# Rescheduling the intra-chunk scan pieces: earlier loads for the next piece, fewer steps per piece, and gate groups moved around the Fourier-gated projections

A Trainium2 kernel in Tile, reviewed for correctness before it was run.

## The reference

~~~python
import jax, jax.numpy as jnp
from jax import lax
import numpy as np
D_MODEL = 1024
BATCH = 1
SEQ = 128
DEPTH = 1
DEC_BATCH = 1
DEC_SEQ = 1024
PAST_LEN = 128
GRID_W = 64
N_HEADS_A = 8
HEAD_K = 128
HEAD_V = 128
D_A = N_HEADS_A * HEAD_V
N_GROUPS_B = 4
GROUP_B = 128
D_B = N_GROUPS_B * GROUP_B
CHUNK = 32
EPS = 1e-6
SPLITS = (D_A, 2 * D_A, 3 * D_A, 4 * D_A, 5 * D_A, 5 * D_A + D_B, 5 * D_A + 2 * D_B,
          5 * D_A + 2 * D_B + D_MODEL)
D_IN = 5 * D_A + 2 * D_B + 2 * D_MODEL
kernel_name = "hgrn2_fnet_gated_diffusion_step"
def rms_norm(x, w):
    xf = x.astype(jnp.float32)
    y = xf * lax.rsqrt(jnp.mean(xf * xf, axis=-1, keepdims=True) + EPS)
    return (y * w.astype(jnp.float32)).astype(x.dtype)
def layer_lower_bounds(lb_raw):
    p = jax.nn.softmax(lb_raw.astype(jnp.float32), axis=0)
    cs = jnp.cumsum(p, axis=0)
    return cs - cs[0:1]
def grid_pos_embed(length, d):
    rows = length // GRID_W
    r = jnp.repeat(jnp.arange(rows, dtype=jnp.float32), GRID_W)
    col = jnp.tile(jnp.arange(GRID_W, dtype=jnp.float32), rows)
    nf = d // 4
    freqs = 1.0 / (10000.0 ** (jnp.arange(nf, dtype=jnp.float32) / nf))
    def emb(p):
        a = p[:, None] * freqs[None, :]
        return jnp.concatenate([jnp.sin(a), jnp.cos(a)], axis=-1)
    return jnp.concatenate([emb(r), emb(col)], axis=-1)
def hgrn2_chunk_scan(q, log_f, k, v, s0):
    B, L, H, _ = q.shape
    n = L // CHUNK
    def to_chunks(t):
        return t.reshape(B, n, CHUNK, H, t.shape[-1]).transpose(1, 0, 3, 2, 4)
    qc, gc, kc, vc = to_chunks(q), to_chunks(log_f), to_chunks(k), to_chunks(v)
    mask = jnp.tril(jnp.ones((CHUNK, CHUNK), dtype=bool))[:, :, None]
    def step(S, inp):
        qi, gi, ki, vi = inp
        b = jnp.cumsum(gi, axis=-2)
        diff = b[..., :, None, :] - b[..., None, :, :]
        decay = jnp.exp(jnp.where(mask, diff, -jnp.inf))
        att = jnp.einsum('bhtc,bhsc,bhtsc->bhts', qi, ki, decay)
        o = (jnp.einsum('bhts,bhsv->bhtv', att, vi)
             + jnp.einsum('bhtc,bhcv->bhtv', qi * jnp.exp(b), S))
        b_last = b[..., -1:, :]
        S_new = (jnp.exp(b_last[..., 0, :])[..., None] * S
                 + jnp.einsum('bhsc,bhsv->bhcv', ki * jnp.exp(b_last - b), vi))
        return S_new, o
    S_fin, o = lax.scan(step, s0, (qc, gc, kc, vc))
    o = o.transpose(1, 0, 3, 2, 4).reshape(B, L, H, -1)
    return o, S_fin
def forget_gate(fpre, lb):
    lbh = lb.reshape(N_HEADS_A, HEAD_K)
    log_f = jnp.logaddexp(jnp.log(lbh), jnp.log1p(-lbh) + jax.nn.log_sigmoid(fpre))
    return log_f, 1.0 - jnp.exp(log_f)
def mixer(h, lb_f, lb_b, w_in, gnorm_w, w_pa, w_pb, w_o, s0_f, s0_b):
    B, L, _ = h.shape
    proj = h @ w_in
    q, ff, fb, vi, zA, u, zB, gA, gB = jnp.split(proj, SPLITS, axis=-1)
    def heads(t):
        return t.reshape(B, L, N_HEADS_A, -1).astype(jnp.float32)
    qh = jax.nn.silu(heads(q))
    vh = heads(vi)
    logf_f, k_f = forget_gate(heads(ff), lb_f)
    logf_b, k_b = forget_gate(heads(fb), lb_b)
    o_f, S_f = hgrn2_chunk_scan(qh, logf_f, k_f, vh, s0_f.astype(jnp.float32))
    o_b_rev, S_b = hgrn2_chunk_scan(qh[:, ::-1], logf_b[:, ::-1], k_b[:, ::-1], vh[:, ::-1],
                                    s0_b.astype(jnp.float32))
    o = o_f + o_b_rev[:, ::-1]
    o = o * lax.rsqrt(jnp.mean(o * o, axis=-1, keepdims=True) + EPS)
    o = o * gnorm_w.astype(jnp.float32).reshape(N_HEADS_A, HEAD_V)
    yA = (o.reshape(B, L, D_A) * jax.nn.silu(zA.astype(jnp.float32))).astype(h.dtype)
    ug = u.astype(jnp.float32).reshape(B, L, N_GROUPS_B, GROUP_B)
    yF = jnp.fft.fft2(ug, axes=(1, 3), norm='ortho').real.reshape(B, L, D_B)
    yB = (yF * jax.nn.silu(zB.astype(jnp.float32))).astype(h.dtype)
    merged = jax.nn.sigmoid(gA) * (yA @ w_pa) + jax.nn.sigmoid(gB) * (yB @ w_pb)
    return merged @ w_o, S_f, S_b
def setup_inputs(seed: int = 0) -> dict:
    key = jax.random.key(seed)
    ks = jax.random.split(key, 16)
    D = D_MODEL
    f32 = jnp.float32
    return {
        "x_prompt": jax.random.normal(ks[0], (BATCH, SEQ, D), f32),
        "x_sample": jax.random.normal(ks[1], (DEC_BATCH, DEC_SEQ, D), f32),
        "state_hgrn": 0.3 * jax.random.normal(ks[2], (DEC_BATCH, DEPTH, 2, N_HEADS_A, HEAD_K, HEAD_V), f32),
        "c": jax.random.normal(ks[3], (DEC_BATCH, D), f32),
        "c_ctx": jax.random.normal(ks[4], (D,), f32),
        "norm_w": 1.0 + 0.01 * jax.random.normal(ks[5], (DEPTH, D), f32),
        "w_ada": 0.5 * D ** -0.5 * jax.random.normal(ks[6], (DEPTH, D, 3 * D), f32),
        "b_ada": 0.02 * jax.random.normal(ks[7], (DEPTH, 3 * D), f32),
        "w_in": D ** -0.5 * jax.random.normal(ks[8], (DEPTH, D, D_IN), f32),
        "lb_raw": 0.5 * jax.random.normal(ks[9], (DEPTH, 2, D_A), f32),
        "gnorm_w": 1.0 + 0.01 * jax.random.normal(ks[10], (DEPTH, D_A), f32),
        "w_pa": D_A ** -0.5 * jax.random.normal(ks[11], (DEPTH, D_A, D), f32),
        "w_pb": D_B ** -0.5 * jax.random.normal(ks[12], (DEPTH, D_B, D), f32),
        "w_o": D ** -0.5 * jax.random.normal(ks[13], (DEPTH, D, D), f32),
        "final_norm_w": 1.0 + 0.01 * jax.random.normal(ks[14], (D,), f32),
    }
def reference(x_prompt, x_sample, state_hgrn, c, c_ctx, norm_w, w_ada, b_ada, w_in, lb_raw,
              gnorm_w, w_pa, w_pb, w_o, final_norm_w):
    D = D_MODEL
    lbs = layer_lower_bounds(lb_raw)
    xp = x_prompt
    xs = x_sample + grid_pos_embed(x_sample.shape[1], D).astype(x_sample.dtype)[None]
    Bp = xp.shape[0]
    zero_state = jnp.zeros((Bp, N_HEADS_A, HEAD_K, HEAD_V), jnp.float32)
    ctx_states = []
    for l in range(DEPTH):
        mod_p = jax.nn.silu(c_ctx) @ w_ada[l] + b_ada[l]
        sh_p, sc_p, gt_p = mod_p[:D], mod_p[D:2 * D], mod_p[2 * D:]
        hp = rms_norm(xp, norm_w[l]) * (1.0 + sc_p) + sh_p
        out_p, sf, sb = mixer(hp, lbs[l, 0], lbs[l, 1], w_in[l], gnorm_w[l], w_pa[l], w_pb[l],
                              w_o[l], zero_state, zero_state)
        xp = xp + gt_p * out_p
        ctx_states.append(jnp.stack([sf, sb], axis=1).astype(x_prompt.dtype))
        mod_s = jax.nn.silu(c) @ w_ada[l] + b_ada[l]
        sh_s, sc_s, gt_s = mod_s[:, None, :D], mod_s[:, None, D:2 * D], mod_s[:, None, 2 * D:]
        hs = rms_norm(xs, norm_w[l]) * (1.0 + sc_s) + sh_s
        out_s, _, _ = mixer(hs, lbs[l, 0], lbs[l, 1], w_in[l], gnorm_w[l], w_pa[l], w_pb[l],
                            w_o[l], state_hgrn[:, l, 0], state_hgrn[:, l, 1])
        xs = xs + gt_s * out_s
    y_prompt = rms_norm(xp, final_norm_w)
    y_sample = rms_norm(xs, final_norm_w)
    new_state = jnp.stack(ctx_states, axis=1)
    return (y_prompt, y_sample, new_state)
_drawn_inputs = setup_inputs
def setup_inputs(seed=0):
    import zlib
    import numpy as np
    out = dict(_drawn_inputs(seed))
    spreads = {}
    factors = {'state_hgrn': 200.0, 'norm_w': 16.872, 'gnorm_w': 200.0, 'final_norm_w': 179.858}
    for name, (base, spread) in spreads.items():
        noise = np.random.default_rng([zlib.crc32(name.encode()), seed]).standard_normal(out[name].shape)
        drawn = base * np.exp(spread * noise) if base else spread * noise
        out[name] = __import__('jax').numpy.asarray(drawn.astype(out[name].dtype))
    for name, factor in factors.items():
        out[name] = (out[name] * factor).astype(out[name].dtype)
    return out
~~~

## The kernel before

This version passed the check below.

Parts that the change does not touch are left out, as marked.

~~~python
from contextlib import ExitStack, contextmanager
from itertools import chain, cycle
import numpy as np
import concourse.bass as bass
import concourse.tile as tile
from concourse import mybir
from concourse._compat import with_exitstack
from concourse.masks import make_identity
F32 = mybir.dt.float32
F32R = mybir.dt.float32r
I32 = mybir.dt.int32
AF = mybir.ActivationFunctionType
ALU = mybir.AluOpType
PSUM = bass.MemoryType.PSUM
P = 128
D = 1024
KT = D // P
LC = 128
LS = 1024
T = LC + LS
NCH = T // P
TW = 384
NT = T // TW
NH = 8
NG = 4
DEPTH = 1
GRID_W = 64
ROWS = LS // GRID_W
EPS = 1e-6
LEVELS = (1, 2, 4, 8, 16)
LATE_V = (2, 3)
LATER = 60
AHEAD = 4
STEP = 6
LATE_GT = -10
POOL_ADD = (4, 4, 5)
DVE_MUL = ()
DVE_LO = (6,)
DVE_W = ()
DVE_2 = (4, 7)
SUMS = (0, 0, 0)
WARM2 = (0, 0, 0, 0, 1, 0)
WARM = (0, 0, 2, 1, 2, 2)
STARTUP = "X0 X1 X2 A0 E0 A1 A2 A3 S0 S1 M0 H0 J0 W0 Q0 R0 S2 M1 J1 I0 W1 H1 Q1 T0 R1 M2 H2 J2 W2 Q2 I1 R2 T1 M3 J3 I2 W3 H3 Q3 R3 T2 M4 H4 J4 I3 Q4 R4 T3 M5 H5 J5 I4 Q5 R5 T4 M6 H6 I5 J6 Q6 R6 T5 M7 H7 J7 Q7 I6 R7 T6 I7 T7"
PRODUCTS = (1, 5, 6, 2, 7, 4, 3)
EARLY = (1, 2, 4)
GATES = 4
LATE = (8, 16)
GRAN = 8
PIECES = ((0, 640), (640, T))
PATTERN = (['VEVVEVVEVVEVV', 'VEVLVVLEVVLVVLEVVLVVLELFLF'] + 6 * ['EYLFYLEYLFLEFFFLEFLFLF'] +
           ['YLFYLFYLFLFFFLFLFLF', 'YFYFYFFF'])
HW = T // 2
W0 = 1280
FA = 2 * T // GRAN
SW = HW // 2
H1W = 640
def view(ap, off, dims):
    return bass.AP(ap.tensor, ap.offset + off, [list(ap.ap[0])] + [list(d) for d in dims])
@with_exitstack
def diffusion_step(ctx: ExitStack, tc: tile.TileContext, xT, x_tok, w_pr, w_v, w_ada, w_ada_gt,
                   w_pab, w_o, state, vecs, b_gt, fnorm, pos_c, pos_row_t, pos_col_t, masks_i, mask_d, chan_dft, ctx_dft,
                   seq_dft, sign_row, y, new_state):
    nc = tc.nc
    def pool(name, bufs, **kw):
        return tc.tile_pool(name=name, bufs=bufs, reuse_waits="tile", **kw)
    const = ctx.enter_context(pool("const", 1))
    dram = ctx.enter_context(tc.tile_pool(name="dram", bufs=1, space=bass.MemoryType.DRAM))
    banks = {}
    def open_psum(**bufs):
        stack = ExitStack()
        for tag, n in bufs.items():
# ... lines 73 to 75 left out
    v_dr = dram.tile([NH, P, NCH, P], F32, name="v_dr")
    ya_dr = dram.tile([NH, P, T], F32, name="ya_dr")
    yb_dr = dram.tile([NG, P, T], F32, name="yb_dr")
    q_dr = dram.tile([NH, P, T], F32, name="q_dr")
    kk_dr = dram.tile([NH, P, 2, T], F32, name="kk_dr")
    qq_dr = dram.tile([NH, P, 2, T], F32, name="qq_dr")
    fa_dr = dram.tile([NH, P, 2 * T // GRAN + NCH * 32], F32, name="fa_dr")
    f_dr = dram.tile([NH, P, 2, T], F32, name="f_dr")
    gz_dr = dram.tile([NH, P, T], F32, name="gz_dr")
    u_dr = dram.tile([NG, P, T], F32, name="u_dr")
    yf_dr = dram.tile([NG, P, T], F32, name="yf_dr")
    pa_dr = dram.tile([KT, P, T], F32, name="pa_dr")
    pb_dr = dram.tile([KT, P, T], F32, name="pb_dr")
    gt_dr = dram.tile([2, D], F32, name="gt_dr")
    g_dr = dram.tile([2, KT, P, T], F32, name="g_dr")
    @contextmanager
    def later(n):
        p = tc.cur_priority
        tc.cur_priority = p + n
        yield
        tc.cur_priority = p + 1
    def dense_ps():
        return banks["d"].tile([P, 512], F32, tag="d", name="d_ps")
    def scan_ps(tag="s"):
        return banks[tag].tile([P, 512], F32, tag=tag, name=tag + "_ps")
    ident = const.tile([P, P], F32, name="ident")
    make_identity(nc, ident)
    ones = const.tile([P, P], F32, name="ones")
    nc.vector.memset(ones, 1.0)
    eps = const.tile([P, 1], F32, name="eps")
    nc.vector.memset(eps, EPS)
    small = const.tile([P, 64], F32, name="small")
# ... lines 108 to 110 left out
    pos = const.tile([P, 2 + 4 * (ROWS + GRID_W)], F32, name="pos")
# ... lines 112 to 115 left out
    m_i = const.tile([P, len(LEVELS), 32], I32, name="m_i")
    m_d = const.tile([P, 32], F32, name="m_d")
    lb = const.tile([P, 16], F32, name="lb")
    omlb = const.tile([P, 16], F32, name="omlb")
    lbw = const.tile([P, 4, 16], F32, name="lbw")
# ... lines 121 to 128 left out
    sc = const.tile([P, KT, 2], F32, name="sc")
    nc.scalar.activation(sc, cv, AF.Sigmoid)
    nc.vector.tensor_tensor(out=sc, in0=sc, in1=cv, op=ALU.mult)
    b1 = const.tile([P, 8], F32, name="b1")
    nc.vector.tensor_scalar(out=b1, in0=b_col[:, 8:16], scalar1=1.0, scalar2=None, op0=ALU.add)
    std0 = const.tile([P, 1], F32, name="std0")
# ... lines 135 to 142 left out
    h1 = [[(ha if k < 4 else hb).tile([P, H1W], F32R, name=f"h1{p}{k}") for p in "hl"] for k in range(KT)]
    h2 = [[(b12 if k < 4 else hb).tile([P, HW], F32R, name=f"h2{p}{k}") for p in "hl"] for k in range(KT)]
# ... lines 145 to 147 left out
    def load_w(src, n_kt, width, pool, raws=1, eng=nc.gpsimd, sfx="", bufs=None):
        raw = pool.tile([P, n_kt, width], F32, tag="wr", name="w_raw", bufs=raws)
        nc.sync.dma_start(raw, src)
        return split_w(raw, n_kt, width, pool, eng, sfx, bufs)
    def split_w(raw, n_kt, width, pool, eng=nc.gpsimd, sfx="", bufs=None):
        hi = pool.tile([P, n_kt, width], F32R, tag="wh" + sfx, name="w_hi", bufs=bufs)
        nc.scalar.copy(hi, raw)
        lo = pool.tile([P, n_kt, width], F32R, tag="wl" + sfx, name="w_lo", bufs=bufs)
        eng.tensor_tensor(out=lo, in0=raw, in1=hi.bitcast(F32), op=ALU.subtract)
        return hi, lo
    last_pe = []
    def queued(ins):
        if last_pe:
            tc.add_manual_dep(ins.ins, last_pe.pop().name,
# ... lines 162 to 168 left out
    def mm3(out, pairs, mm=nc.tensor.matmul, first=True, last=True, **kw):
        n = len(pairs)
        for i, (sh, sl_, mh, ml) in enumerate(pairs):
            mm(out, lhsT=sh, rhs=mh, start=first and i == 0, stop=False, **kw)
            mm(out, lhsT=sh, rhs=ml, start=False, stop=False, **kw)
            mm(out, lhsT=sl_, rhs=mh, start=False, stop=last and i == n - 1, **kw)
    with pool("st", 1, side="right") as st, pool("st2", 2, side="right") as st2:
        sc32 = st.tile([P, KT, 32], F32, name="sc32")
# ... lines 177 to 182 left out
        xs = [st.tile([P, KT, TW], F32, name=f"xs{t}") for t in range(NT)]
        rstd = st.tile([P, T], F32, name="rstd")
        WAB = 4
        last_ada = []
        def load_ada(k):
            wa = st2.tile([P, KT, 2 * P], F32, tag="wa", name="wa", bufs=WAB)
            last_ada.append(nc.sync.dma_start(wa, w_ada[k]))
            return wa
        def statistics(t):
# ... lines 192 to 194 left out
            if mode == 0:
                ssum = st2.tile([P, TW], F32, name="ssum")
            for half in range(2):
# ... lines 198 to 205 left out
                if half:
                    sq = vb.tile([P, KT, 2 * P], F32, tag=("wh", "wl", "wh")[t], name="sq2").rearrange("p k n -> p (k n)")
                    sq = sq[:, :4 * TW].rearrange("p (k t) -> p k t", t=TW)
                else:
                    sq = st2.tile([P, 4, TW], F32, name="sq", bufs=1)
# ... lines 211 to 227 left out
            rs = st2.tile([P, 3], F32, name="rs")
# ... lines 229 to 238 left out
            dg = st2.tile([P, 3, P], F32, name="dg", bufs=1)
# ... lines 240 to 242 left out
            nc.tensor.matmul(rb, lhsT=ones, rhs=dg, start=True, stop=True)
            nc.scalar.copy(rstd[:, t * TW:(t + 1) * TW], rb)
        def modulation(k, wa):
            mod = scan_ps()
            gemv(mod, wa, 2 * P)
            md = st2.tile([P, 2 * P], F32, name="md", bufs=1)
            nc.scalar.copy(md, mod[:, :2 * P])
            mc = mod[:, 2 * P:]
            for i in range(2):
                nc.tensor.matmul(mc[:, 2 * i:2 * i + 2], lhsT=md[:, i * P:(i + 1) * P], rhs=sl[:, 0:2], start=True, stop=True)
            ab = st.tile([P, 4], F32, tag=f"ab{k}", name="ab")
# ... lines 254 to 263 left out
        def normalise(k, t, ab):
            o = t * TW
            xk = xs[t][:, k, :]
            if t == 2 and k not in DVE_2:
                hi, lo = h_at(k, o, T)
                (nc.vector if k in DVE_MUL else nc.gpsimd).tensor_tensor(out=xk, in0=xk, in1=rstd[:, o:], op=ALU.mult)
                nc.scalar.activation(xk, xk, AF.Identity, bias=ab[:, 3:4], scale=ab[:, 1:2])
                nc.scalar.copy(hi, xk)
                (nc.vector if k in DVE_LO else nc.gpsimd).tensor_tensor(out=lo, in0=xk, in1=hi.bitcast(F32), op=ALU.subtract)
                return
# ... lines 274 to 283 left out
        def gate0(k, a, b):
            for i in range(2):
# ... lines 286 to 290 left out
                if k == KT - 1:
                    n = -(-(b - a) // SW)
                    w = (b - a) // n
                    for p in range(n):
                        go = va.tile([P, SW], F32, tag="vo", name="go", bufs=2)[:, :w]
# ... lines 296 to 298 left out
        e_raw = vb.tile([P, KT, 2 * P], F32, tag="wr", name="w_raw")
        e_hi, e_lo = (va.tile([P, KT, 2 * P], F32R, tag="w" + x, name="e_" + x) for x in "hl")
        was, abs_ = [], []
        for what in STARTUP.split():
# ... lines 303 to 315 left out
            elif step == "W":
                ks = slice(2 * k, 2 * k + 2)
                nc.scalar.copy(e_hi[:, ks], e_raw[:, ks])
                (nc.vector if k in DVE_W else nc.gpsimd).tensor_tensor(out=e_lo[:, ks], in0=e_raw[:, ks], in1=e_hi[:, ks].bitcast(F32), op=ALU.subtract)
            elif step in "HJI":
# ... lines 321 to 325 left out
        with later(LATER):
            for n in range(4):
                wa = st2.tile([P, KT, 2 * P], F32, tag="wa", name="wa", bufs=4)
                nc.sync.dma_start(wa, w_ada_gt[n])
                bg = st2.tile([P, TW], F32, tag="ssum", name="bg")[0:2, :2 * P]
# ... lines 331 to 333 left out
                md = st2.tile([P, 2 * P], F32, name="md", bufs=1)
                nc.scalar.copy(md, mod[:, :2 * P])
                mr = mod[0:2, 2 * P:]
                nc.tensor.matmul(mr, lhsT=sl[:, 0:2], rhs=md, start=True, stop=True)
                nc.vector.tensor_tensor(out=bg, in0=bg, in1=mr, op=ALU.add)
                nc.sync.dma_start(gt_dr[:, n * 2 * P:(n + 1) * 2 * P], bg)
    def project_v(pr, chunks):
        raw = vb.tile([P, KT, 2 * P], F32, tag="wr", name="w_raw")
        nc.sync.dma_start(raw, w_v[pr])
        hi, lo = split_w(raw, KT, 2 * P, (vb, va)[pr % 2])
        for c in chunks:
            ps = dense_ps()[:, :2 * P]
            mm3(ps, [(*h_at(k, c * P, (c + 1) * P), hi[:, k, :], lo[:, k, :]) for k in range(KT)])
            vo = va.tile([P, SW], F32, tag="vo", name="vo", bufs=2)[:, :2 * P].rearrange("p (h v) -> p h v", h=2)
# ... lines 348 to 350 left out
    for w in (0, 3, 2, 1):
        tp = tstack.enter_context(pool(f"tp{w}", 1, side="right"))
        tm[w] = [[tp.tile([P, HW], F32R, name=f"t{w}{p}{k}") for p in "hl"] for k in range(4)]
    with pool("tg", 1, side="right") as tg:
        for pr in range(NH // 2):
            with tc.issue_after(last_ada[-1].ins):
                project_v(pr, range(5 if pr in LATE_V else 0, NCH))
            for k in ((0,1,2,3), (), (), ())[pr]:
                for j in range(2):
                    js = slice(j * SW, (j + 1) * SW)
                    r = tg.tile([P, 2, 2, SW], F32, name="r")
# ... lines 362 to 366 left out
                    ts = tg.tile([P, 4, SW], F32, name="ts")
                    for w, (x0, x1) in enumerate(((r[:, 0, 1], r[:, 0, 0]), (r[:, 1, 1], ts[:, 0]), (r[:, 1, 1], r[:, 0, 1]),
                                                  (r[:, 1, 0], ts[:, 1]))):
                        nc.vector.tensor_tensor(out=ts[:, w], in0=x0, in1=x1, op=ALU.subtract)
                        hi, lo = tm[w][k]
                        nc.scalar.copy(hi[:, js], ts[:, w])
                        nc.vector.tensor_tensor(out=lo[:, js], in0=ts[:, w], in1=hi[:, js].bitcast(F32), op=ALU.subtract)
    ph1.close()
# ... lines 375 to 381 left out
    def load_head(p, hd, tags=("kk", "qq", "fa")):
        kk, qq = (p.tile([P, 2, T], F32, tag=t, name=t) for t in tags[:2])
        nc.sync.dma_start(kk, kk_dr[hd])
        nc.sync.dma_start(qq, qq_dr[hd])
        fa = p.tile([P, FA + NCH * 32], F32, tag=tags[2], name="fa")
        nc.sync.dma_start(fa, fa_dr[hd])
        return kk, qq, fa[:, :FA], fa[:, FA:].rearrange("p (c t) -> p c t", t=32)
    def flat(x):
        return x.rearrange("p d t -> p (d t)")
    def grow(ff, kk, qq, m, w=T, g=1):
        n, mg, wg = w // (2 * m), m // g, w // g
        dims = [[2 * m, n], [w + m, 2], [1, m]]
        for x, off, step in ((qq, wg + mg, -(wg + mg)), (kk, mg, wg - mg)):
            xv = view(x, 0, dims)
            nc.vector.tensor_tensor(out=xv, in0=xv, in1=view(ff, off, [[2 * mg, n], [step, 2], [0, m]]), op=ALU.mult)
        fv = [view(ff, o, [[wg, 2], [2 * mg, n]]) for o in (0, mg)]
        nc.vector.tensor_tensor(out=fv[0], in0=fv[0], in1=fv[1], op=ALU.mult)
    def halves(x, km, m, w=T):
        nc.scalar.copy(km.rearrange("p (b i m) -> p b i m", i=2, m=m), view(x, 0, [[2 * m, w // (2 * m)], [w + m, 2], [1, m]]))
    def merge(a32, m, ps, n):
        pv = ps[:, :n * 32].rearrange("p (c t) -> p c t", t=32)
# ... lines 403 to 411 left out
    def fourier():
        cu = lp.tile([P, 2, W0], F32, tag="kk", name="cu")
# ... lines 414 to 421 left out
        for g in range(NG):
            nc.sync.dma_start(u, u_dr[g])
            wk = flat(lp.tile([P, 2, W0], F32, tag="qq", name="wk"))
# ... lines 425 to 429 left out
            nc.tensor.matmul(vc[:, :2 * P], lhsT=u[:, :LC], rhs=cd, start=True, stop=True)
            nc.scalar.copy(vcs, vc[:, :2 * P])
            yc = fps()
            for i in range(2):
                nc.tensor.matmul(yc[:, :P], lhsT=vcs[:, i, :], rhs=xd[:, i, :], start=i == 0, stop=i == 1)
            nc.scalar.copy(yf[:, :LC], yc[:, :P])
            ul = u[:, LC:]
            nc.gpsimd.tensor_tensor(out=pm[:, 0, 1:512], in0=ul[:, 1:512], in1=view(u, LC + 1023, [[-1, 511]]), op=ALU.add)
# ... lines 438 to 444 left out
            nc.vector.tensor_copy(fo[:, 3, 0:1], pm[:, 1, 256:257])
            yield
            for f in range(4):
                ps = fps()
                for i in range(2):
                    nc.tensor.matmul(ps[:, i * P:(i + 1) * P], lhsT=fo[:, f, i * P:(i + 1) * P], rhs=cd[:, f // 2, :],
                                     start=True, stop=True)
                nc.scalar.copy(fo[:, f], ps[:, :2 * P])
                if f % 2:
                    yield
            ps = fps()
            nc.tensor.matmul(ps[0:1, :P], lhsT=pm[:, 0, 256:257], rhs=cd[:, 0, :], start=True, stop=True)
            nc.scalar.copy(v256, ps[0:1, :P])
            vf = fo.rearrange("p f (i c) -> p f i c", i=2)
            os_ = pm[:, 1, :257]
            for odd in range(2):
                n = 256 if odd else 257
                for f in (2 + odd, odd):
                    tab = lp.tile([P, 2, 257], F32, name="tab")
                    nc.sync.dma_start(tab, seq_dft[:, f])
                    ps = fps()
                    for i in range(2):
                        nc.tensor.matmul(ps[:, :n], lhsT=vf[:, f, i, :], rhs=tab[:, i, :n], start=i == 0,
                                         stop=i == 1 and f != 0)
                    if f == 0:
                        nc.tensor.matmul(ps[:, :n], lhsT=v256, rhs=sr, start=False, stop=True)
                    if f > 1:
                        nc.scalar.copy(os_[:, :n], ps[:, :n])
                r0 = 0 if odd else 1
                nu = 256 if odd else 255
                nc.vector.tensor_tensor(out=view(yf, LC + odd, [[2, n]]), in0=ps[:, :n], in1=os_[:, :n], op=ALU.subtract)
                nc.vector.tensor_tensor(out=view(yf, LC + 1024 - 2 * r0 - odd, [[-2, nu]]), in0=ps[:, r0:r0 + nu],
                                        in1=os_[:, r0:r0 + nu], op=ALU.add)
                if odd:
                    nc.sync.dma_start(yf_dr[g], yf)
                yield
    def pieces():
        x = lp.tile([P, 2, W0], F32, tag="qq", name="px")
        z = lp.tile([P, 2, W0], F32, tag="kk", name="pz")
        sm_ = lp.tile([P, 2, 257], F32, tag="tab", name="ps").rearrange("p a b -> p (a b)")
        todo = [(hd, t0, t1) for hd in range(NH) for t0, t1 in PIECES]
        def load(hd, t0, t1):
            w = t1 - t0
            nc.sync.dma_start(x[:, 0, :2 * w].rearrange("p (d t) -> p d t", d=2), f_dr[hd, :, :, t0:t1])
            nc.sync.dma_start(z[:, 1, :w], q_dr[hd, :, t0:t1])
        load(*todo[0])
        for i, (hd, t0, t1) in enumerate(todo):
            w, n = t1 - t0, (t1 - t0) // P
            ff, qq, kk, q, k0 = x[:, 0, :2 * w], x[:, 1, :2 * w], z[:, 0, :2 * w], z[:, 1, :w], z[:, 1, w:2 * w]
            a32 = sm_[:, :n * 32].rearrange("p (c t) -> p c t", t=32)
            fa = sm_[:, n * 32:n * 32 + 2 * w // GRAN].rearrange("p (d t) -> p d t", d=2)
            for d in range(2):
                ds, es = slice(d * w, (d + 1) * w), slice((1 - d) * w, (2 - d) * w)
                nc.scalar.activation(kk[:, ds], ff[:, ds], AF.Identity, bias=ones[:, 0:1], scale=-1.0)
                nc.vector.tensor_tensor(out=qq[:, es], in0=q, in1=ff[:, ds], op=ALU.mult)
            nc.vector.tensor_tensor(out=k0, in0=kk[:, :w], in1=kk[:, w:], op=ALU.add)
            yield
            for m, m2 in zip((0,) + EARLY, EARLY + (0,)):
                ps = scan_ps()
                within(ps, k0, q, n, nc.tensor.matmul)
                merge(a32, m, ps, n)
                if m2:
                    halves(kk, k0, m2, w)
                    halves(qq, q, m2, w)
                    grow(ff, kk, qq, m2, w)
                else:
                    nc.scalar.copy(fa, ff.rearrange("p (d t) -> p d t", d=2)[:, :, 0:w:GRAN])
                    nc.sync.dma_start(kk_dr[hd, :, :, t0:t1], kk.rearrange("p (d t) -> p d t", d=2))
                    nc.sync.dma_start(qq_dr[hd, :, :, t0:t1], qq.rearrange("p (d t) -> p d t", d=2))
                    nc.sync.dma_start(fa_dr[hd, :, :FA].rearrange("p (d t) -> p d t", d=2)[:, :, t0 // GRAN:t1 // GRAN], fa)
                    nc.sync.dma_start(fa_dr[hd, :, FA + t0 // P * 32:FA + t1 // P * 32], sm_[:, :n * 32])
                    if i + 1 < len(todo):
                        load(*todo[i + 1])
                yield
    four = chain(fourier(), pieces())
    with pool("se", 1) as se, pool("sl", 1) as sl_, pool("sp", 1) as sp:
        def split(src, eng):
            hi, lo = (sl_.tile([P, 4, P], F32R, tag=x, name="w" + x, bufs=5) for x in "hl")
            nc.scalar.copy(hi, src)
            eng.tensor_tensor(out=lo, in0=src, in1=hi.bitcast(F32), op=ALU.subtract)
            return hi, lo
        def pair(n, evacs):
            raw = sp.tile([P, KT, 2 * P], F32, name="raw")
            for d in range(2):
                ks = slice(4 * d, 4 * d + 4)
                (nc.scalar if n == 1 else nc.sync).dma_start(raw[:, ks], w_pr[n][:, ks])
            s1, s2 = (sp.tile([P, 4, P], F32, name=x) for x in ("s1", "s2"))
            (a11, a21), (a12, a22) = [[raw[:, 4 * d:4 * d + 4, i * P:(i + 1) * P] for i in range(2)] for d in range(2)]
            def weights(i):
                if i in (1, 2, 4):
                    return split({1: a11, 2: a12, 4: a22}[i], nc.gpsimd)
                out, x, y, op = {5: (s1, a21, a22, ALU.add), 6: (s2, s1, a11, ALU.subtract),
                                 7: (a21, a11, a21, ALU.subtract), 3: (s2, a12, s2, ALU.subtract)}[i]
                nc.vector.tensor_tensor(out=out, in0=x, in1=y, op=op)
                return split(out, nc.vector)
            mov = {1: h1[:4], 2: h1[4:], 3: h2[4:], 4: tm[3], 5: tm[0], 6: tm[1], 7: tm[2]}
            w = {i: weights(i) for i in PRODUCTS}
            ps, x, cs = {}, {}, {}
            def keep(i, j):
                x[i, j] = se.tile([P, SW], F32, tag=f"x{i}", name=f"x{i}", bufs=2)
                nc.scalar.copy(x[i, j], ps["a", j])
            def result(b, h, j, i, bank):
                if (b, j) not in cs:
                    cs[b, j] = se.tile([P, 2, SW], F32, tag="c", name="c", bufs=4)
                c = cs[b, j]
                if i is None:
                    nc.scalar.copy(c[:, h], ps[bank, j])
                else:
                    nc.vector.tensor_tensor(out=c[:, h], in0=ps[bank, j], in1=x[i, j], op=ALU.add)
            def done(b, j):
                evac, dst = evacs[b]
                evac(cs[b, j], j)
                nc.sync.dma_start(dst.rearrange("p (h j t) -> p h j t", h=2, j=2)[:, :, j, :], cs[b, j])
            for i in PRODUCTS:
                bank = {5: "d", 3: "d", 2: "b"}.get(i, "a")
                for j in range(2):
                    js = slice(j * SW, (j + 1) * SW)
                    if i in (1, 5, 2):
                        ps[bank, j] = any_ps()[:, :SW]
                    mm3(ps[bank, j], [(w[i][0][:, k, :], w[i][1][:, k, :], mov[i][k][0][:, js], mov[i][k][1][:, js])
                                      for k in range(4)], first=i in (1, 5, 2), skip_group_check=True)
                    if i in (1, 6, 7):
                        keep(i, j)
                    if i == 2:
                        result(0, 0, j, 1, "b")
                    elif i == 7:
                        result(1, 1, j, 7, "d")
                    elif i == 4:
                        result(1, 0, j, None, "a")
                        done(1, j)
                    elif i == 3:
                        result(0, 1, j, 6, "d")
                        done(0, j)
                if i in (() if n < 3 else (1, 5, 6, 2, 7, 3) if n < 12 else (5, 6, 2, 7, 3)):
                    next(four, None)
        def plain(c, j):
            pass
        def sigmoid(c, j):
            nc.scalar.activation(c, c, AF.Sigmoid)
        def silu(c, j, gain=None):
            sg = se.tile([P, 2, SW], F32, name="sg")
            nc.scalar.activation(sg, c, AF.Sigmoid)
            if gain is None:
                nc.gpsimd.tensor_tensor(out=c, in0=c, in1=sg, op=ALU.mult)
            else:
                nc.vector.scalar_tensor_tensor(out=c, in0=c, scalar=gain, in1=sg, op0=ALU.mult, op1=ALU.mult)
        def forget(i):
            def ev(c, j):
                nc.scalar.activation(c, c, AF.Sigmoid)
                nc.scalar.activation(c, c, AF.Identity, bias=lb[:, i:i + 1], scale=omlb[:, i:i + 1])
            return ev
        def silu_gain(hd):
            return lambda c, j: silu(c, j, gn_col[:, hd:hd + 1])
        def silu_fourier(g):
            yf = yfs[g // 2][:, g % 2]
            nc.sync.dma_start(yf, yf_dr[g])
            def ev(c, j):
                silu(c, j)
                nc.gpsimd.tensor_tensor(out=c, in0=c, in1=yf.rearrange("p (h j t) -> p h j t", h=2, j=2)[:, :, j, :],
# ... lines 604 to 606 left out
        for g in range(0, NG, 2):
            pair(n, ((plain, u_dr[g]), (plain, u_dr[g + 1])))
            n += 1
        for hd in range(NH):
            pair(n, ((silu, q_dr[hd]), (forget(hd), f_dr[hd, :, 0, :])))
            pair(n + 1, ((forget(8 + hd), f_dr[hd, :, 1, :]), (silu_gain(hd), gz_dr[hd])))
            n += 2
        for j in range(1, KT):
            if j == GATES:
                for _ in four:
                    pass
                yfs = [lp.tile([P, 2, T], F32, tag=t, name="yfs") for t in ("kk", "qq")]
                for g in range(0, NG, 2):
                    pair(n, ((silu_fourier(g), yb_dr[g]), (silu_fourier(g + 1), yb_dr[g + 1])))
                    n += 1
                first = load_head(lp, 0, ("kk", "qq", "tab"))
            pair(n, ((sigmoid, g_dr[0, j]), (sigmoid, g_dr[1, j])))
            n += 1
        tstack.close()
        pw = hstack.enter_context(pool("pw", 1, side="right"))
        def split_v(raws):
            w = []
            for i, raw in enumerate(raws):
                hi, lo = (pw.tile([P, 2, 2 * P], F32R, name=f"v{x}{i}") for x in "hl")
                nc.scalar.copy(hi, raw)
                (nc.vector if i % 2 else nc.gpsimd).tensor_tensor(out=lo, in0=raw, in1=hi.bitcast(F32), op=ALU.subtract)
                w += [(hi[:, k, :], lo[:, k, :]) for k in range(2)]
            return w
        raw = sp.tile([P, KT, 2 * P], F32, name="raw")
# ... lines 636 to 645 left out
    def scan_blocks(hd, kk, qq, fa, a32):
        kk2, qq2 = flat(kk), flat(qq)
        for m in LATE:
            ps = scan_ps()
            km = s0[0].tile([P, T], F32, name="km", bufs=2)
            halves(kk2, km, m)
            qm = s0[0].tile([P, T], F32, name="qm", bufs=1)
            halves(qq2, qm, m)
            grow(fa, kk2, qq2, m, g=GRAN)
            within(ps, km, qm, NCH, matmul)
            merge(a32, m, ps, NCH)
            yield
        att = s1.tile([P, NCH, P], F32, name="att", bufs=2)
        ps = scan_ps()
        for c in range(NCH):
            for j in range(4):
                t0, t1 = c * P + 32 * j, c * P + 32 * (j ^ 1)
                matmul(ps[32 * j:32 * j + 32, c * 32:c * 32 + 32], lhsT=kk[:, j % 2, t0:t0 + 32],
                       rhs=qq[:, 1 - j % 2, t1:t1 + 32], start=True, stop=True)
        grow(fa, kk2, qq2, 32, g=GRAN)
        for j in range(4):
            r = slice(32 * j, 32 * j + 32)
            nc.scalar.copy(att[r, :, r], a32[r])
            o = 32 * (j ^ 1)
            nc.scalar.copy(att[r, :, o:o + 32], ps[r, :NCH * 32].rearrange("p (c t) -> p c t", t=32))
        yield
        for c0, c1 in ((0, 5), (5, 9)):
            ps = scan_ps()
            for c in range(c0, c1):
                for j in range(2):
                    t0, t1 = c * P + 64 * j, c * P + 64 * (1 - j)
                    matmul(ps[64 * j:64 * j + 64, (c - c0) * 64:(c - c0) * 64 + 64], lhsT=kk[:, j, t0:t0 + 64],
                           rhs=qq[:, 1 - j, t1:t1 + 64], start=True, stop=True)
            for j in range(2):
                r = slice(64 * j, 64 * j + 64)
                nc.scalar.copy(att[r, c0:c1, 64 * (1 - j):64 * (1 - j) + 64],
                               ps[r, :(c1 - c0) * 64].rearrange("p (c t) -> p c t", t=64))
        grow(fa, kk2, qq2, 64, g=GRAN)
        tot = s1.tile([P, 2, NCH], F32, name="tot", bufs=2)
        nc.vector.tensor_copy(tot, fa.rearrange("p (d t) -> p d t", d=2)[:, :, 0:T // GRAN:P // GRAN])
        heads[hd] = (kk, qq, att, tot)
        yield
    def scan_rest(hd):
        kk, qq, att, tot = heads.pop(hd)
        vt = s1.tile([P, T], F32, name="vt").rearrange("p (c v) -> p c v", v=P)
        nc.sync.dma_start(vt, v_dr[hd])
        S = s1.tile([P, 2, KT, P], F32, name="S")
        nc.sync.dma_start(S[:, 0, 0, :], state[0, hd])
        nc.sync.dma_start(S[:, 1, KT - 1, :], state[1, hd])
        ns = s2.tile([P, TW], F32, tag="gz", name="ns", bufs=3)[:, :2 * P].rearrange("p (d v) -> p d v", d=2)
        jobs = [(0, 0), (1, 0)]
# ... lines 697 to 699 left out
        for b in range(0, len(jobs), 4):
            kt_ps = scan_ps("o")
            for n, (d, c) in enumerate(jobs[b:b + 4]):
                transpose(kt_ps[:, n * P:(n + 1) * P], in_=kk[:, d, c * P:(c + 1) * P], identity=ident)
            kts.append(s2.tile([P, HW], F32, name="kt_sb", bufs=4)[:, :4 * P].rearrange("p (c t) -> p c t", c=4))
            nc.scalar.copy(kts[-1], kt_ps)
            if b % 8:
                yield
        for b in range(0, len(jobs), 4):
            kv = scan_ps("o")
            for n, (d, c) in enumerate(jobs[b:b + 4]):
# ... lines 711 to 719 left out
            if b % 8:
                yield
        for d in range(2):
            nc.sync.dma_start(new_state[hd, d], ns[:, d, :])
        ss = s1.tile([P, NCH], F32, name="ss", bufs=2)
        ons = []
# ... lines 726 to 731 left out
        for g in range(3):
            ps = scan_ps("o")
            for c in range(3 * g, 3 * g + 3):
                oc = ps[:, (c - 3 * g) * P:(c - 3 * g + 1) * P]
                matmul(oc, lhsT=att[:, c, :], rhs=vt[:, c, :], start=True, stop=c == 0)
                if c:
                    for d in range(2):
                        matmul(oc, lhsT=qq[:, 1 - d, c * P:(c + 1) * P], rhs=S[:, d, c - 1, :], start=False, stop=d == 1)
            on = s2.tile([P, HW], F32, tag="kt_sb", name="on", bufs=4)[:, :TW].rearrange("p (c t) -> p c t", c=3)
            for c in range(3):
# ... lines 742 to 746 left out
            last = ps, on
            yield
        scaled(2, *last)
        for g in range(3):
            gz = s2.tile([P, TW], F32, name="gz", bufs=3)
            nc.sync.dma_start(gz, gz_dr[hd, :, g * TW:(g + 1) * TW])
            yt = scan_ps("o")
            for c in range(3):
                transpose(yt[:, c * P:(c + 1) * P], in_=ons[g][:, c, :], identity=ident)
            nc.vector.tensor_tensor(out=gz, in0=yt[:, :TW], in1=gz, op=ALU.mult)
            if hd == NH - 1 and g < 2:
                if g == 0:
                    ys2.append(new_y(3, 0))
                a, b = g * TW, min((g + 1) * TW, HW)
                hi, lo = (x[:, a:b] for x in ys2[3])
                nc.scalar.copy(hi, gz[:, :b - a])
                nc.vector.tensor_tensor(out=lo, in0=gz[:, :b - a], in1=hi.bitcast(F32), op=ALU.subtract)
            nc.sync.dma_start(ya_dr[hd, :, g * TW:(g + 1) * TW], gz)
            yield
    def new_y(k, h):
        return [yps[h].tile([P, HW], F32R, tag=f"y{x}{k}", name=f"y{x}{k}") for x in "hl"]
    def load_y(src, k, h, eng=nc.gpsimd):
# ... lines 769 to 771 left out
        else:
            yr = yrp.tile([P, HW], F32, name="yr", bufs=2)
            nc.sync.dma_start(yr, src[:, h * HW:(h + 1) * HW])
        nc.scalar.copy(hi, yr)
        eng.tensor_tensor(out=lo, in0=yr, in1=hi.bitcast(F32), op=ALU.subtract)
        return hi, lo
    def branch(i, j, h, ys, w, mm=matmul, new_ps=dense_ps):
        for t in range(2):
            ts, a = slice(t * SW, (t + 1) * SW), h * HW + t * SW
            gs = (gx[t] if gx else y2).tile([P, SW], F32, name="gs", bufs=3)
# ... lines 782 to 787 left out
            else:
                nc.vector.tensor_tensor(out=gs, in0=gs, in1=ps, op=ALU.mult)
                nc.gpsimd.tensor_tensor(out=out, in0=out, in1=gs, op=ALU.add)
            yield
    def load_pab(j, k0):
        return load_w(w_pab[j, :, k0:k0 + 4, :], 4, P, y2, raws=2)
    def late_v():
        for n, pr in enumerate(LATE_V):
# ... lines 796 to 799 left out
            raws = [s2.tile([P, HW], F32, tag="kt_sb", name="raw", bufs=4) for i in range(4)]
# ... lines 801 to 808 left out
            for c in range(5):
                ps = dense_ps()[:, :2 * P]
                for d in range(2):
                    mm3(ps, [(*h_at(k, c * P, (c + 1) * P), *w[k]) for k in range(4 * d, 4 * d + 4)], matmul, d == 0, d == 1)
                    if d == 0:
                        yield
                vo = s2.tile([P, TW], F32, tag="gz", name="vo", bufs=3)[:, :2 * P].rearrange("p (h v) -> p h v", h=2)
                nc.vector.tensor_copy(vo, ps.rearrange("p (h v) -> p h v", h=2))
                nc.sync.dma_start(v_dr[2 * pr:2 * pr + 2, :, c, :].rearrange("h p v -> p h v"), vo)
                yield
    def dense():
        nonlocal merged, y2, yrp
# ... lines 821 to 824 left out
        merged = mp.tile([P, KT, T], F32, name="merged")
# ... lines 826 to 828 left out
        for i, k0, src in ((1, KT, yb_dr), (0, 0, ya_dr)):
            for h in range(2):
# ... lines 831 to 834 left out
                for j in range(KT):
                    if i == 0 and h and j == AHEAD:
                        ys2.extend(load_y(ya_dr[4 + k], k, 0) for k in range(3))
                    yield from branch(i, j, h, ys, load_pab(j, k0))
    merged = y2 = yrp = None
    yps, y_raw, ys2 = [yc], [], []
# ... lines 841 to 844 left out
    for n in range(NH + 2):
        if 0 < n < NH - 1:
            loaded.append(load_head((lp, *s0)[(n + 1) % 3], n + 1, ("kk", "qq", "fa" if (n + 1) % 3 else "tab")))
        blocks = scan_blocks(n, *loaded[n]) if n < NH else iter(())
        done, rest = rest, scan_rest(n - 1) if 0 < n <= NH else iter(())
# ... lines 850 to 860 left out
    fw = op.tile([P, D], F32, name="fw")
    pc = op.tile([P, 512], F32, name="pc")
    wo = []
    def load_wo(k):
        wr = op.tile([P, D], F32, name="wr")
        nc.sync.dma_start(wr, w_o[k])
        hi, lo = (op.tile([P, D], F32R, name=f"w{x}{k}") for x in "hl")
        nc.scalar.copy(hi, wr)
        nc.vector.tensor_tensor(out=lo, in0=wr, in1=hi.bitcast(F32), op=ALU.subtract)
        wo.append((hi, lo))
# ... lines 871 to 874 left out
    def ahead(n, split):
        if n < len(steps):
            if split:
                ws.append(split_w(raws.pop(0), 4, P, y2, nc.vector))
            else:
                raws.append(y2.tile([P, 4, P], F32, tag="wr", name="w_raw"))
# ... lines 881 to 899 left out
    for c in range(NCH):
        cs_ = slice(c * P, (c + 1) * P)
        mh = o2.tile([P, KT, P], F32R, name="mh")
        ml = o2.tile([P, KT, P], F32R, name="ml")
        for ks in [slice(k, k + 1) for k in range(KT)] if c == 0 else [slice(0, KT)]:
            nc.scalar.copy(mh[:, ks, :], merged[:, ks, cs_])
            (nc.gpsimd if c else nc.vector).tensor_tensor(out=ml[:, ks, :], in0=merged[:, ks, cs_],
                                                          in1=mh[:, ks, :].bitcast(F32), op=ALU.subtract)
        if c < 2:
            gt = op.tile([P, D], F32, name="gt")
            with tc.issue_after(last_gs[LATE_GT].ins):
                nc.sync.dma_start(gt, gt_dr[c].partition_broadcast(P))
        xr = op.tile([P, D], F32, name="xr")
        with tc.issue_after(last_gs[LATE_GT].ins):
            nc.sync.dma_start(xr, x_tok[cs_, :])
        if c:
            pr_ = o2.tile([P, 512], F32, name="pr_", bufs=1)
# ... lines 917 to 921 left out
        xo = o2.tile([P, D], F32, name="xo")
        s_ = o2.tile([P, 6], F32, name="s_")
# ... lines 924 to 976 left out
def _layout(x_prompt, x_sample, state_hgrn, c, c_ctx, norm_w, w_ada, b_ada, w_in, lb_raw, gnorm_w, w_pa, w_pb, w_o,
# ... lines 978 to 985 left out
    A, B = D, D // 2
    names = dict(q=(0, A), ff=(A, 2 * A), fb=(2 * A, 3 * A), vi=(3 * A, 4 * A), zA=(4 * A, 5 * A), u=(5 * A, 5 * A + B),
                 zB=(5 * A + B, 5 * A + 2 * B), gA=(5 * A + 2 * B, 6 * A + 2 * B), gB=(6 * A + 2 * B, 7 * A + 2 * B))
    part = {k: w[:, a:b] for k, (a, b) in names.items()}
# ... lines 990 to 992 left out
    for h in range(NH):
        names += [("q", h), ("ff", h), ("fb", h), ("zA", h)]
    for j in range(1, KT):
        if j == GATES:
            names += [("zB", g) for g in range(NG)]
        names += [("gA", j), ("gB", j)]
# ... lines 999 to 1009 left out
def kernel(**inputs):
# ... lines 1011 to 1015 left out
    args = {k: nc.dram_tensor(f"in_{k}", a.shape, mybir.dt.from_np(a.dtype), kind="ExternalInput").ap()
            for k, a in arrays.items()}
    args["y"] = nc.dram_tensor("out_y", (T, D), F32, kind="ExternalOutput").ap()
    args["new_state"] = nc.dram_tensor("out_state", (NH, 2, P, P), F32, kind="ExternalOutput").ap()
# ... lines 1020 to 1026 left out
~~~

## The change

Each piece of the early scan levels is now cut into four interleaving steps instead of five. The last level's matmuls run in the same step as the first products of the following piece. The next piece's forget gates are fetched as soon as the last `grow` and the `fa` copy are finished with them, and its queries are fetched after the last `within`. With fewer steps, the projection pairs call the generator less often. `GATES` moves to 6 so that the work is spread over two more gate pairs before the Fourier-gated projections.

~~~diff
--- before.py
+++ after.py
@@ -43,9 +43,9 @@
 WARM = (0, 0, 2, 1, 2, 2)
 STARTUP = "X0 X1 X2 A0 E0 A1 A2 A3 S0 S1 M0 H0 J0 W0 Q0 R0 S2 M1 J1 I0 W1 H1 Q1 T0 R1 M2 H2 J2 W2 Q2 I1 R2 T1 M3 J3 I2 W3 H3 Q3 R3 T2 M4 H4 J4 I3 Q4 R4 T3 M5 H5 J5 I4 Q5 R5 T4 M6 H6 I5 J6 Q6 R6 T5 M7 H7 J7 Q7 I6 R7 T6 I7 T7"
 PRODUCTS = (1, 5, 6, 2, 7, 4, 3)
 EARLY = (1, 2, 4)
-GATES = 4
+GATES = 6
 LATE = (8, 16)
 GRAN = 8
 PIECES = ((0, 640), (640, T))
 PATTERN = (['VEVVEVVEVVEVV', 'VEVLVVLEVVLVVLEVVLVVLELFLF'] + 6 * ['EYLFYLEYLFLEFFFLEFLFLF'] +
@@ -482,13 +482,15 @@
         x = lp.tile([P, 2, W0], F32, tag="qq", name="px")
         z = lp.tile([P, 2, W0], F32, tag="kk", name="pz")
         sm_ = lp.tile([P, 2, 257], F32, tag="tab", name="ps").rearrange("p a b -> p (a b)")
         todo = [(hd, t0, t1) for hd in range(NH) for t0, t1 in PIECES]
-        def load(hd, t0, t1):
+        def load_f(hd, t0, t1):
             w = t1 - t0
             nc.sync.dma_start(x[:, 0, :2 * w].rearrange("p (d t) -> p d t", d=2), f_dr[hd, :, :, t0:t1])
-            nc.sync.dma_start(z[:, 1, :w], q_dr[hd, :, t0:t1])
-        load(*todo[0])
+        def load_q(hd, t0, t1):
+            nc.sync.dma_start(z[:, 1, :t1 - t0], q_dr[hd, :, t0:t1])
+        load_f(*todo[0])
+        load_q(*todo[0])
         for i, (hd, t0, t1) in enumerate(todo):
             w, n = t1 - t0, (t1 - t0) // P
             ff, qq, kk, q, k0 = x[:, 0, :2 * w], x[:, 1, :2 * w], z[:, 0, :2 * w], z[:, 1, :w], z[:, 1, w:2 * w]
             a32 = sm_[:, :n * 32].rearrange("p (c t) -> p c t", t=32)
@@ -506,17 +508,21 @@
                 if m2:
                     halves(kk, k0, m2, w)
                     halves(qq, q, m2, w)
                     grow(ff, kk, qq, m2, w)
+                    if m2 == EARLY[-1]:
+                        nc.scalar.copy(fa, ff.rearrange("p (d t) -> p d t", d=2)[:, :, 0:w:GRAN])
+                        if i + 1 < len(todo):
+                            load_f(*todo[i + 1])
+                        nc.sync.dma_start(kk_dr[hd, :, :, t0:t1], kk.rearrange("p (d t) -> p d t", d=2))
+                        nc.sync.dma_start(qq_dr[hd, :, :, t0:t1], qq.rearrange("p (d t) -> p d t", d=2))
+                        nc.sync.dma_start(fa_dr[hd, :, :FA].rearrange("p (d t) -> p d t", d=2)[:, :, t0 // GRAN:t1 // GRAN], fa)
+                    yield
                 else:
-                    nc.scalar.copy(fa, ff.rearrange("p (d t) -> p d t", d=2)[:, :, 0:w:GRAN])
-                    nc.sync.dma_start(kk_dr[hd, :, :, t0:t1], kk.rearrange("p (d t) -> p d t", d=2))
-                    nc.sync.dma_start(qq_dr[hd, :, :, t0:t1], qq.rearrange("p (d t) -> p d t", d=2))
-                    nc.sync.dma_start(fa_dr[hd, :, :FA].rearrange("p (d t) -> p d t", d=2)[:, :, t0 // GRAN:t1 // GRAN], fa)
+                    if i + 1 < len(todo):
+                        load_q(*todo[i + 1])
                     nc.sync.dma_start(fa_dr[hd, :, FA + t0 // P * 32:FA + t1 // P * 32], sm_[:, :n * 32])
-                    if i + 1 < len(todo):
-                        load(*todo[i + 1])
-                yield
+        yield
     four = chain(fourier(), pieces())
     with pool("se", 1) as se, pool("sl", 1) as sl_, pool("sp", 1) as sp:
         def split(src, eng):
             hi, lo = (sl_.tile([P, 4, P], F32R, tag=x, name="w" + x, bufs=5) for x in "hl")
@@ -574,9 +580,9 @@
                         done(1, j)
                     elif i == 3:
                         result(0, 1, j, 6, "d")
                         done(0, j)
-                if i in (() if n < 3 else (1, 5, 6, 2, 7, 3) if n < 12 else (5, 6, 2, 7, 3)):
+                if i in (() if n < 3 else (5, 6, 2, 7, 3) if n < 13 else (5, 2, 7, 3)):
                     next(four, None)
         def plain(c, j):
             pass
         def sigmoid(c, j):
~~~

## The check

The check is the build for the chip, then a run in the instruction-level simulator with its race detector on. The run must end, and the outputs must be finite and agree with the reference within bounds. The ways it can end:

A. it passes
B. a data race: two accesses to the same memory (SBUF, PSUM or DRAM) that nothing orders, a PSUM bank conflict among them
C. a semaphore race: a wait that different increments can meet, or an increment or clear that is not ordered with a wait and can change what the wait sees
D. deadlock or hang: instructions wait on each other for ever, whether the build finds the cycle, the simulator stops, or the run times out
E. NaN or inf turns up in an output or on the way
F. wrong values: finite, but they differ from the reference by more than the check allows
G. a read of memory that was never written or still holds another tile's data, or an access out of bounds
H. the build refuses the kernel: no space, an operand or instruction that the hardware rules do not allow, or a check of the builder such as low-precision accumulation
I. the chip stops the program with an error

## The review, before the run

**Program order of `f_dr` and `q_dr` (highest risk).** Tile orders a DRAM read only behind writes that the code has already emitted. The generator must therefore not reach a head before its pairs have been emitted.

- `fourier()` shows 5 yields per group, so at least 20. Any hidden yield only delays `pieces()`.
- `pieces()` now yields 4 times per item, plus one trailing yield. The last level has no yield and runs on into the next item.
- `load_f` of item i > 0 therefore comes at call 20+4i, and `load_q` at call 21+4i. Item 0 loads both at call 21.
- Taking n to start at 1 with the two `u` pairs, pairs 3 to 12 make 5 calls each, and from 13 on 4 each. The call after product 3 is the last of a pair and follows both `done` calls.
- Head hd is complete at the last call of pair 4+2hd, which writes `f_dr[hd, :, 1, :]`. `q_dr[hd]` is complete one pair earlier.

| hd | complete at call | `load_f` at call |
|---|---|---|
| 0 | 5 | 21 |
| 1 | 15 | 28 |
| 2 | 25 | 36 |
| 3 | 35 | 44 |
| 4 | 45 | 52 |
| 5 | 54 | 60 |
| 6 | 62 | 68 |
| 7 | 70 | 76 |

The smallest margin is two calls, so no load precedes its write.

**Exhaustion.** There are 20+64+1 = 85 visible yields, and pairs 3 to 23 make 94 calls. `for _ in four: pass` drains anything left before `yfs` and `load_head` are emitted. Later `next(four, None)` calls do nothing. The trailing yield is harmless.

**`ff` overwritten early.** `m2` runs 1, 2, 4, 0. The new block runs at `m2 == EARLY[-1]`, after `grow(ff, kk, qq, m2, w)`. In the remaining level only `within(ps, k0, q, ...)` and `merge` run, and neither touches `ff`, `kk` or `qq`. The `fa` copy and the `kk` and `qq` stores therefore carry the same values as before. `load_f` is emitted after the `fa` copy, the last reader of `ff`, so Tile sees the write-after-read.

**`load_f` ahead of the `qq` store.** `load_f` writes at most `x[:, 0, :1280]`, while `qq` is `x[:, 1, :2w]`, so they are disjoint. `kk` is in `z[:, 0]`. The next item's writes to `kk` and `qq` are emitted after both stores.

**`q` and `k0`.** `load_q` is emitted after the last `within`. Going from width 512 to 640 it overwrites the first 128 columns of the old `k0`, which only that `within` still reads. This is a tracked write-after-read on one tile.

**`sm_`.** For n=5, `a32` is columns 0–159 and `fa` 160–319. For n=4 they are 0–127 and 128–255. `merge` at level 4 writes only `a32`, so `fa` survives while its store is in flight. The next item's larger `a32` overlaps the old `fa`, but that store is already emitted. The `a32` store still follows the final merge.

**`GATES`.** Both the loop and the name list in `_layout` use the constant, so `w_pr` and the pair sequence move together. `yb_dr` and `load_head(lp, 0, ...)` come later, yet still before the scan phase. The `kk`, `qq` and `tab` tags keep their order: pieces, then `yfs` for the first two, then head 0.

**Space and engines.** No new tile, shape, dtype or operand appears. Each call to `pieces()` still takes at most one `scan_ps()`, including the merged step.

**Numerics.** The arithmetic and its order within each piece are unchanged.

**Least trust.** PSUM slot order deserves it, because `any_ps` and `fps` are not shown. Tiles `a` and `d` of a pair live long. The pieces' `s` tiles are now interleaved at other points, and tag `c` imposes its own first-write order. If `any_ps` draws on the `s` slots, a cycle would need every `s` slot held by one pair's accumulators with a piece's tile queued ahead of that pair's `b` tile. The old version already put pieces between products 5 and 2. The new one only removes insertion points (after 1, and after 6 from n=13 on), so nothing visible creates such a cycle.

A 0.88, B 0.02, C 0.01, D 0.04, E 0.005, F 0.02, G 0.02, H 0.005, I 0.00

Forecast: A

## The result

The version passed the check. It also gave the right result on a Trainium2 chip.

## An earlier try

An earlier version of this change produced NaN or inf:

~~~text
NonfiniteError: f_dr_73 has 81920 nan elements, 50%
~~~

From that version to this one:

~~~diff
--- before.py
+++ after.py
@@ -575,19 +575,19 @@
                         result(0, 0, j, 1, "b")
                     elif i == 7:
                         result(1, 1, j, 7, "d")
                     elif i == 4:
                         result(1, 0, j, None, "a")
                         done(1, j)
                     elif i == 3:
                         result(0, 1, j, 6, "d")
                         done(0, j)
-                if i in (() if n < 3 else (1, 5, 6, 2, 7, 3) if n < 7 else (5, 6, 2, 7, 3)):
+                if i in (() if n < 3 else (5, 6, 2, 7, 3) if n < 13 else (5, 2, 7, 3)):
                     next(four, None)
         def plain(c, j):
             pass
         def sigmoid(c, j):
             nc.scalar.activation(c, c, AF.Sigmoid)
         def silu(c, j, gain=None):
             sg = se.tile([P, 2, SW], F32, name="sg")
             nc.scalar.activation(sg, c, AF.Sigmoid)
             if gain is None:
~~~

## Which parts matter

Each of these was run through the same check:

- the change without its part at lines 47 to 47 (from `GATES = 4`) of the kernel before: passed the check

## Why

**Emission order of `f_dr` decides.** A read of `f_dr[hd]` can wait only for writes already emitted. The generator is advanced by `next(four, None)`, which stands after the `for j` loop, so the call after product 3 follows both `done(0, j)`. Pair 4+2hd writes `f_dr[hd, :, 1, :]` there, because `forget(8 + hd)` is result 0.

Visible code gives 20 `fourier()` yields and then four yields per item. For i > 0, `load_f` of item i comes at call 20+4i, and a head's first piece is item 2hd. In this version pairs 3 to 12 make five calls each and later pairs four. Heads 5, 6 and 7 are complete at calls 58, 66 and 74, and their first loads come at calls 60, 68 and 76. The margin is never below two calls. The kernel before, with five calls per item and its denser list, comes to a least margin of one.

**The earlier try confirms the count.** It differs only in the call list: six calls for pairs 3 to 6, then five. Pair 12 then covers calls 50 to 54, so head 4 is complete at call 54. Its load falls at call 52, after product 2, two calls too early. Head 3 escapes, complete at call 44 and loaded at call 44.

At call 52, pair 11 has written direction 0 of head 4 and pair 12 has not written direction 1. A first piece holds 128 × 2 × 640 = 163840 values, and one direction of it is 81920. That is what "f_dr_73 has 81920 nan elements, 50%" reports. The match fixes a missing direction of a 640-wide piece. That it is head 4 rests on the visible yields.

Keeping the old call list with the new `pieces()` would also break by this count. Head 3 would load at call 44 and be complete at call 48 (not run).

**Early refill of `x`.** `load_f(*todo[i + 1])` follows `grow(ff, kk, qq, m2, w)` and `nc.scalar.copy(fa, ...)`, the last reader of `ff`. The level still to come computes only with `within(ps, k0, q, ...)` and `merge`, which are not given `ff`. The load covers `x[:, 0]`, while `qq` is in `x[:, 1]`, so the `qq` store may still be in flight. Emitting `load_f` before the `fa` copy would give that copy the next piece's gates (not run).

**Late refill of `q`.** `load_q` is emitted after the last `within`. From a 512-wide piece to a 640-wide one, the new `q` covers columns 512 to 639 of `z[:, 1]`, where the old `k0` began. Moving `load_q` up beside `load_f` would destroy operands of the last matmuls (not run).

**`sm_`.** The `fa` columns start at n*32, past `a32`, so the last `merge` does not touch them. The `a32` store stays after that merge, and the `fa` store is emitted before the next item writes.

**`GATES`.** With 6, pairs 3 to 23 make 50 + 44 = 94 calls, more than the 85 visible yields. With 4, pairs 3 to 21 make 86 calls, still more than the 85 visible yields. The run without this part passed, so the new value is not needed for correctness.

**Not settled.** `any_ps`, `fps` and some of `fourier()` are left out. The absence of a slot cycle in PSUM therefore rests on the passing build and run, not on a full count. No run tried the new `pieces()` with its loads at other places.

## On a chip

A simulator pass shows one timing, and the DMA skill page ("DMA: Bandwidth & Descriptors") says that DMAs through one engine are not ordered and that only the full completion semaphore shows landed data, so a missing wait that the race detector did not flag could show only on a chip. Here this version also gave the right result on a Trainium2 chip; how often it was run there is not shown.

## The review in hindsight

The forecast was right, and the step that decided it was the table of calls, above all "`load_f` of item i > 0 therefore comes at call 20+4i" set against "Head hd is complete at the last call of pair 4+2hd". The same count applied to the earlier try's call list puts head 4 at call 52 for the load and 54 for the write, which fits the failure that was reported.

The review also noted that one `GATES` constant drives both the loop and the name list, and that the `for _ in four: pass` drain precedes `yfs`. The run without that part bears out that the old value, 4, works as well. The caution on PSUM slot order was fair, since the helpers are left out, and the run gave no sign of trouble there.

## What to carry to other kernels

When a generator emits consumers between a producer's steps, removing a yield or moving a load earlier changes which producers have been emitted by then. Recount, for every trip, the call at which each load is emitted against the call at which the last write of its data is emitted. Check the late trips too: in the earlier try, by the visible count, the margin shrank head by head and first went negative at head 4. A NaN count in the error, divided by the size of the read, gives the share that was not yet written, which helps to find the missing part.
